# A change to a kernel

A Trainium2 kernel in raw Bass. Each change is traced through the code before it is run; then its result is given, and at the end why.

## The inputs

From the reference program:

~~~python
D_MODEL = 1024
BATCH = 1
SEQ = 256
DEPTH = 2
DEC_BATCH = 8
DEC_SEQ = 1
PAST_LEN = 1024
PAGE_SIZE = 128
N_POOL_LAYERS = (DEPTH + 1) // 2
N_NSA_LAYERS = DEPTH // 2
POOL_WINDOWS = (2, 4, 8, 16)
N_POOL_GROUPS = len(POOL_WINDOWS)
POOL_GROUP = D_MODEL // N_POOL_GROUPS
POOL_BUF = max(POOL_WINDOWS) - 1
N_HEADS = 16
HEAD_DIM = D_MODEL // N_HEADS
N_KV_HEADS = 4
GQA = N_HEADS // N_KV_HEADS
CMP_BLOCK = 32
SLC_BLOCK = 64
SLC_TOPK = 16
WINDOW = 512
Q_BLOCK = 64
N_BRANCH = 3
KV_W = N_KV_HEADS * HEAD_DIM
Q_W = N_HEADS * HEAD_DIM
NSA_IN_COLS = Q_W + 6 * KV_W + N_BRANCH * N_HEADS
FORCE_BONUS = 1000.0
D_FF = 3584
N_EXPERTS = 8
TOP_K = 2
EPS = 1e-6
NEG = -1e30
kernel_name = 'pool_nsa_hybrid_decode_step'
_drawn_inputs = setup_inputs
def setup_inputs(seed: int = 0) -> dict:
    key = jax.random.key(seed)
    k = jax.random.split(key, 24)
    f32 = jnp.float32
    n_pages = PAST_LEN // PAGE_SIZE
    n_used = DEC_BATCH * n_pages
    n_phys = n_used + n_used // 4
    win_buf = min(WINDOW, PAST_LEN)
    def nrm(kk, shape, s):
        return jax.random.normal(kk, shape, f32) * s
    page_table = jax.random.permutation(k[5], n_phys)[:n_used].astype(jnp.int32).reshape(DEC_BATCH, n_pages)
    return {
        'x_prompt': nrm(k[0], (BATCH, SEQ, D_MODEL), 1.0),
        'x_sample': nrm(k[1], (DEC_BATCH, DEC_SEQ, D_MODEL), 1.0),
        'state_pool': nrm(k[2], (N_POOL_LAYERS, DEC_BATCH, POOL_BUF, D_MODEL), 1.0),
        'cache_kv': nrm(k[3], (N_NSA_LAYERS, n_phys, PAGE_SIZE, 4, N_KV_HEADS, HEAD_DIM), 1.0),
        'state_win': nrm(k[4], (N_NSA_LAYERS, DEC_BATCH, win_buf, 2, N_KV_HEADS, HEAD_DIM), 1.0),
        'page_table': page_table,
        'norm_mix': 1.0 + nrm(k[6], (DEPTH, D_MODEL), 0.05),
        'w_pool': nrm(k[7], (N_POOL_LAYERS, N_POOL_GROUPS, POOL_GROUP, POOL_GROUP), POOL_GROUP ** -0.5),
        'pool_scale': 0.5 + nrm(k[8], (N_POOL_LAYERS, D_MODEL), 0.05),
        'w_nsa_in': nrm(k[9], (N_NSA_LAYERS, D_MODEL, NSA_IN_COLS), D_MODEL ** -0.5),
        'w_cmp_k': (1.0 + nrm(k[10], (N_NSA_LAYERS, CMP_BLOCK, N_KV_HEADS), 0.1)) / CMP_BLOCK,
        'w_cmp_v': (1.0 + nrm(k[11], (N_NSA_LAYERS, CMP_BLOCK, N_KV_HEADS), 0.1)) / CMP_BLOCK,
        'w_nsa_out': nrm(k[12], (N_NSA_LAYERS, Q_W, D_MODEL), Q_W ** -0.5),
        'norm_ffn': 1.0 + nrm(k[13], (DEPTH, D_MODEL), 0.05),
        'w_ffn_gate': nrm(k[14], (N_POOL_LAYERS, D_MODEL, D_FF), D_MODEL ** -0.5),
        'w_ffn_up': nrm(k[15], (N_POOL_LAYERS, D_MODEL, D_FF), D_MODEL ** -0.5),
        'w_ffn_down': nrm(k[16], (N_POOL_LAYERS, D_FF, D_MODEL), D_FF ** -0.5),
        'w_router': nrm(k[17], (N_NSA_LAYERS, D_MODEL, N_EXPERTS), D_MODEL ** -0.5),
        'w_moe_gate': nrm(k[18], (N_NSA_LAYERS, N_EXPERTS, D_MODEL, D_FF), D_MODEL ** -0.5),
        'w_moe_up': nrm(k[19], (N_NSA_LAYERS, N_EXPERTS, D_MODEL, D_FF), D_MODEL ** -0.5),
        'w_moe_down': nrm(k[20], (N_NSA_LAYERS, N_EXPERTS, D_FF, D_MODEL), D_FF ** -0.5),
        'norm_final': 1.0 + nrm(k[21], (D_MODEL,), 0.05),
    }
def setup_inputs(seed=0):
    import zlib
    import numpy as np
    out = dict(_drawn_inputs(seed))
    spreads = {}
    factors = {'w_cmp_k': 8.0, 'w_cmp_v': 6.163}
    for name, (base, spread) in spreads.items():
        noise = np.random.default_rng([zlib.crc32(name.encode()), seed]).standard_normal(out[name].shape)
        drawn = base * np.exp(spread * noise) if base else spread * noise
        out[name] = __import__('jax').numpy.asarray(drawn.astype(out[name].dtype))
    for name, factor in factors.items():
        out[name] = (out[name] * factor).astype(out[name].dtype)
    return out
~~~

## The kernel

This version passes the check below. Parts that the changes do not touch are left out, as marked.

~~~python
from contextlib import ExitStack
import numpy as np
import concourse.bass as bass
from concourse import mybir
F32 = mybir.dt.float32
I32 = mybir.dt.int32
ALU = mybir.AluOpType
ACT = mybir.ActivationFunctionType
AX = mybir.AxisListType.X
P = 128
D = 1024
NC = D // P
TP = 256
TS = 8
T = TP + TS
EPS = 1e-6
NEG = -1e30
POOL_WINDOWS = (2, 4, 8, 16)
POOL_BUF = 15
NH, NKV, GQA, HD = 16, 4, 4, 64
KVW = NKV * HD
QW = NH * HD
PAST = 1024
PAGE = 128
NPAGE = PAST // PAGE
CMP = 32
NCMP_P = TP // CMP
NCMP_D = PAST // CMP
SLC = 64
NSLC_D = PAST // SLC
WIN = 512
FORCE = 1000.0
SCALE = HD ** -0.5
DFF = 3584
NE = 8
FG = 512
NG = DFF // FG
FS = FG // P
NSLOT = 7
TILE = NC * FG
TT = T // 3
CT = 32
NT = 3
CAP = NT * CT
NTC = 3
MAXI = NE + 8
EXPERT_TILES = 3 * NG
USES_BEFORE = 4
LOOP0 = NE - 1
MOE_ORDER = [(0, 0), (1, 0)] + [x for g in range(1, NG) for x in ((0, g), (1, g), (2, g - 1))] + [(2, NG - 1)]
SLOPES = np.exp2(-8.0 * np.arange(1, NH + 1, dtype=np.float32) / NH).astype(np.float32)
# ... lines 52 to 69 left out
    kp, g, k2 = np.arange(2)[:, None, None], np.arange(4)[None, :, None], np.arange(2)[None, None, :]
# ... lines 71 to 91 left out
def const_columns():
    at, cols = 0, {}
    for name, a in constants().items():
        cols[name] = (at, a.shape[1])
        at += a.shape[1]
    return cols, at
class Steps:
    def __init__(self, eng, sem):
        self.eng, self.sem, self.n, self.per, self.it = eng, sem, 0, 0, None
    def __call__(self, ins):
        ins.then_inc(self.sem, 1)
        self.n += 1
    def settle(self):
        if self.it is None:
            self.eng.wait_ge(self.sem, self.n)
        else:
            self.eng.wait_ge(self.sem, self.it * self.per + self.n)
    def loop(self, it, per):
        self.it, self.per, self.start = it, per, self.n
    def end(self):
        assert self.n - self.start == self.per, (self.n - self.start, self.per)
        self.it = None
def bc(ap, axis, n):
    shape = list(ap.shape)
    shape.insert(axis, n)
    return ap.unsqueeze(axis).to_broadcast(shape)
def build(nc, x_prompt, x_sample, state_pool, cache_kv, state_win, page_table, norm_mix, w_pool, pool_scale,
# ... lines 119 to 123 left out
    with ctx:
        def sb(name, shape, dt=F32):
            return ctx.enter_context(nc.sbuf_tensor(name, shape, dt))
        def sem(name):
            return ctx.enter_context(nc.semaphore(name))
        mm = nc.tensor.matmul
        tr = nc.tensor.transpose
# ... lines 131 to 133 left out
        def K(name, rows=P):
            a, n = cols[name]
            return cst[0:rows, a:a + n]
# ... lines 137 to 153 left out
        AR = 15800
        arena = sb("arena", [P, AR])
        banks = ctx.enter_context(nc.psum_tensor("banks", [P, 8, 512], F32))
        def carve(base, *sizes):
            out, at = [], 0
            for n in sizes:
                out.append(base[:, at:at + n])
                at += n
            assert at <= base.shape[1], (at, base.shape)
            return out
# ... lines 164 to 185 left out
        KC_, VC_, KS_, VS_, KW_, VW_ = range(6)
# ... lines 187 to 198 left out
        KPART_SLOT = (5, 6, 0, 1, 2, 0)
        kpart = [ring[:, KPART_SLOT[p], :].rearrange("p (i c n) -> p i c n", i=4, c=4) for p in range(6)]
        V_BUF = (3, 5, 6, 1, 2, 0, 3, 1)
# ... lines 202 to 206 left out
        picked = arena[:, 4752:4752 + 512]
        cmp_rows = vcz_f.rearrange("p (m d) -> p m d", m=2 * TS)
        KT = kt_f.rearrange("p (s i t) -> p s i t", s=2, i=4)
        vcT = vcT_f.rearrange("p (b a n) -> p b a n", b=TS, a=2)
        kcT = kcT_f.rearrange("p (b a n) -> p b a n", b=TS, a=2)
        PR_f, PT_f = carve(ring[:, (Q_SLOT0 + 1) % NSLOT, :], 4 * 512, 4 * 512)
        odn = sc_w[:, 0:2 * KVW].rearrange("p (b n) -> p b n", b=2)
        PR = PR_f.rearrange("p (s r t) -> p s r t", s=4, r=2)
        PT = PT_f.rearrange("p (s t) -> p s t", s=4)
        pst = pst_f.rearrange("p (s n r) -> p s n r", s=4, n=4)
        NEG_MAX, SUM, INV_SUM, WEIGHT = range(4)
# ... lines 218 to 248 left out
        xt_ps, xt_act, xt_dve, st_ps, st_sb, vec_ps, vec_sb, wkT_ps, wkT_sb, wb_ready = (
            sem(n) for n in ("xt_ps", "xt_act", "xt_dve", "st_ps", "st_sb", "vec_ps", "vec_sb", "wkT_ps", "wkT_sb",
                             "wb_ready"))
        sq_ready, ms_ready, rms_ready, h_ready = (sem(n) for n in ("sq_ready", "ms_ready", "rms_ready", "h_ready"))
        po_ps, po_sb, pooled, mixed, pool_added = (sem(n) for n in ("po_ps", "po_sb", "pooled", "mixed", "pool_added"))
        gu_ps, silu_done, hid_done, down_ps, ffn_added = (sem(n) for n in (
            "gu_ps", "silu_done", "hid_done", "down_ps", "ffn_added"))
        proj_ps, proj_act, proj_dve, nat_ps, nat_act, nat_dve, gates_ps, gate_e, gates_ready = (sem(n) for n in (
            "proj_ps", "proj_act", "proj_dve", "nat_ps", "nat_act", "nat_dve", "gates_ps", "gate_e", "gates_ready"))
        qz_zero, qz_ready, cp_ready, vcp_ps, vcp_sb, rep_ps, vcz_ready, cs_ps, cs_in, cs_exp, cs_w, pcT_ps, pcT_sb = (
            sem(n) for n in ("qz_zero", "qz_ready", "cp_ready", "vcp_ps", "vcp_sb", "rep_ps", "vcz_ready", "cs_ps",
                             "cs_in", "cs_exp", "cs_w", "pcT_ps", "pcT_sb"))
        kt_ps, kt_act, kt_dve, sc_done, comp_ps, comp_read, picked_all, xc_ps, kc_sb, kc_used = (sem(n) for n in (
            "kt_ps", "kt_act", "kt_dve", "sc_done", "comp_ps", "comp_read", "picked_all", "xc_ps", "kc_sb", "kc_used"))
        dec_read, dec_max, dec_exp, imp_in, imp_ps, gd_ps, dprob = (sem(n) for n in (
            "dec_read", "dec_max", "dec_exp", "imp_in", "imp_ps", "gd_ps", "dprob"))
        ps_ps, ps_in, ps_max, ps_exp, pw_ready, pt_ps, pt_sb, pv_done, o_sb = (sem(n) for n in (
            "ps_ps", "ps_in", "ps_max", "ps_exp", "pw_ready", "pt_ps", "pt_sb", "pv_done", "o_sb"))
        vcn_ps, vcn_sb, pdt_ps, pdt_sb, od_ps, od_sb, wo_ps, wo_added = (sem(n) for n in (
            "vcn_ps", "vcn_sb", "pdt_ps", "pdt_sb", "od_ps", "od_sb", "wo_ps", "wo_added"))
        xn_ps, xn_act, xn_dve, lg_ps, top_gap, top_exp, sel_ready, pos_ps, table_ready = (sem(n) for n in (
            "xn_ps", "xn_act", "xn_dve", "lg_ps", "top_gap", "top_exp", "sel_ready", "pos_ps", "table_ready"))
        P_ready, G_ready, xe_ps, xe_sb, mgu_ps, msilu, mhid, mt_ps, mt_sb, mdn_ps = (sem(n) for n in (
            "P_ready", "G_ready", "xe_ps", "xe_sb", "mgu_ps", "msilu", "mhid", "mt_ps", "mt_sb", "mdn_ps"))
        gt_ps, gt_sb, yn_sb, so_ps, so_added, yt_ps, yt_act, yt_dve, y_stored = (sem(n) for n in (
            "gt_ps", "gt_sb", "yn_sb", "so_ps", "so_added", "yt_ps", "yt_act", "yt_dve",
            "y_stored"))
# ... lines 276 to 282 left out
        N_PROJ = 21
        ROUNDS = 12
        def slot_view(s, shape):
            if shape == "up":
                return ring[:, s, :].rearrange("p (c f) -> p c f", c=NC)
            return ring[:, s, :].rearrange("p (q n) -> p q n", q=FS)
        def extra(s):
            return 16 if s in (O_TILE0 % NSLOT, (O_TILE0 + 1) % NSLOT) else 0
        def wait_tile(eng, t):
            eng.wait_ge(tile_in[t % NSLOT], 16 * (t // NSLOT + 1) + (16 if t >= O_TILE0 else 0))
        def wait_expert_tile(eng, i, j):
            s, u = j % NSLOT, j // NSLOT
            eng.wait_ge(tile_in[s], i * (16 * 3) + (16 * (USES_BEFORE + u + 1) + extra(s)))
        def ffn_tile(wg, wu, wd, j):
            g, kind = divmod(j, 3)
            if kind < 2:
                w = (wg, wu)[kind]
                return w.rearrange("(c p) f -> p c f", p=P)[:, :, g * FG:(g + 1) * FG], "up"
            return wd.rearrange("(q p) n -> p q n", p=P)[:, g * FS:(g + 1) * FS, :], "down"
        def part_value(p):
            return 16 * (4 if p == 2 else 8 if p == 5 else 16)
        def vb_value(b):
            return 16 * 9 * (1 + (V_BUF[b] in V_BUF[:b]))
        GCOL = QW + 6 * KVW
# ... lines 307 to 309 left out
        def _(sp):
# ... lines 311 to 317 left out
            for g in range(4):
                sp.dma_start(wpool[:, g], w_pool[0, g].rearrange("(c p) e -> p c e", p=P)).then_inc(wpool_in, 16)
            def load_pages(b, half, dst, c0, c1, done):
                for n in range(4):
                    at = b * NPAGE + half * 4 + n
                    pid = sp.value_load(pages[0:1, at:at + 1], min_val=0, max_val=cache_kv.shape[1] - 1)
                    src = cache_kv[0, bass.ds(pid, 1)].rearrange("o t s k d -> (o t) (s k d)")
                    sp.dma_start(dst[:, n], src[:, c0:c1]).then_inc(done, 16)
            def key_part(p):
                for i in range(4):
                    b = 2 * i + p // 3
                    if p % 3 < 2:
                        load_pages(b, p % 3, kpart[p][:, i], 2 * KVW, 3 * KVW, kp_in[KPART_SLOT[p]])
                    else:
                        sp.dma_start(kpart[p][:, i], state_win[0, b, :, 0].rearrange("(c p) k d -> p c (k d)", p=P)
                                     ).then_inc(kp_in[KPART_SLOT[p]], 16)
            def values(b):
                buf, done = vbuf[b], vb_in[V_BUF[b]]
                for half in range(2):
                    load_pages(b, half, buf[:, half * 1024:(half + 1) * 1024].rearrange("p (n c) -> p n c", n=4),
                               3 * KVW, 4 * KVW, done)
                sp.dma_start(buf[:, 2048:3072].rearrange("p (c n) -> p c n", c=4),
                             state_win[0, b, :, 1].rearrange("(c p) k d -> p c (k d)", p=P)).then_inc(done, 16)
            def out_tile(n):
                t = O_TILE0 + n
                for k2 in range(2):
                    r0 = (2 * n + k2) * GQA * HD
                    sp.dma_start(slot_view(t % NSLOT, "down")[HD * k2:HD * (k2 + 1)],
                                 w_nsa_out[0, r0:r0 + GQA * HD].rearrange("(g d) n -> d g n", d=HD)
                                 ).then_inc(tile_in[t % NSLOT], 16)
            for t in range(EXPERT_TILES + 5):
# ... lines 349 to 374 left out
                if NSLOT <= t < NSLOT + 2 * TS:
# ... lines 376 to 380 left out
                    if m >= 3:
                        sp.wait_ge(comp_ps, m - 2)
                    load_pages(m // 2, m % 2, stage[m % 3], 0, 2 * KVW, stage_in[m % 3])
            sp.wait_ge(gu_ps, FS * NG)
# ... lines 385 to 391 left out
            values(0)
            sp.wait_ge(kt_ps, 8 * 3)
            key_part(5)
            for b in range(1, 6):
                sp.wait_ge(kt_ps, 8 * (1, 2, 4, 5, 6)[b - 1])
                values(b)
            sp.wait_ge(od_ps, 1)
# ... lines 399 to 404 left out
            def expert_tile(i, j, weights):
                s = j % NSLOT
                if j >= NSLOT:
                    kind, g = MOE_ORDER[j - NSLOT]
                    sp.wait_ge((mgu_ps, mgu_ps, mdn_ps)[kind], i * NG + (g + 1))
                elif not isinstance(i, int) or i > 0:
                    kind, g = MOE_ORDER[j + 2 * NSLOT]
                    sp.wait_ge((mgu_ps, mgu_ps, mdn_ps)[kind], (i - 1) * NG + (g + 1))
                kind, g = MOE_ORDER[j]
                src, shape = ffn_tile(*weights, 3 * g + kind)
                sp.dma_start(slot_view(s, shape), src).then_inc(tile_in[s], 16)
# ... lines 416 to 424 left out
            def dyn(w, e):
                return w[0, bass.ds(e, 1)].rearrange("o a b -> (o a) b")
# ... lines 427 to 447 left out
        def _(gp):
# ... lines 449 to 462 left out
            gp.memset(kcz_f, 0.0).then_inc(qz_zero, 1)
            gp.wait_ge(nat_act, 5)
            gp.wait_ge(nat_dve, 4)
            for j in range(2):
                rows = slice(j * P, (j + 1) * P)
# ... lines 468 to 476 left out
        def _(pe):
            def norm_sums(k):
                for c in range(NC):
                    pe.wait_ge(sq_ready, NC * k + c + 1)
                    last = mm(banks[:, 0, 0:T], ones, sq[:, c], start=(c == 0), stop=(c == NC - 1))
                last.then_inc(ms_ready, 1)
            def h_chunk(k, c):
                pe.wait_ge(h_ready, NC * k + c + 1)
            def keep_clock(n, bank):
                for _ in range(n):
                    mm(banks[:, bank, :], ones, cst[:, 0:512], start=True, stop=True)
# ... lines 488 to 490 left out
            for c in range(NC):
                for j in range(2):
                    tr(banks[:, c, j * P:(j + 1) * P], x_nat[:, j, c * P:(c + 1) * P], ident)
                tr(banks[:, c, TP:T], xs_nat[0:TS, c * P:(c + 1) * P], ident[0:TS, 0:TS]).then_inc(xt_ps, 1)
            pe.wait_ge(vecs_in, 6 * 16)
            pe.wait_ge(xt_dve, 3)
            tr(banks[:, 2, 0:48], vec_rows[:, :], ident[0:48, 0:48]).then_inc(vec_ps, 1)
            norm_sums(0)
            n_state = TS * POOL_BUF
# ... lines 500 to 528 left out
            def compress_half(m):
                pe.wait_ge(stage_in[m % 3], 64 * (m // 3 + 1))
                if m == 0:
                    pe.wait_ge(wb_ready, 1)
                else:
                    pe.wait_ge(comp_read, m)
                for n in range(4):
                    last = mm(banks[32 * n:32 * (n + 1), 7, :], wb[:, :, :].rearrange("p q x -> p (q x)"), stage[m % 3][:, n],
                              start=True, stop=True)
                last.then_inc(comp_ps, 1)
            def dense_up(g):
                for s in range(FS):
# ... lines 541 to 619 left out
            for w in range(9):
# ... lines 621 to 624 left out
                if w >= 4:
                    pe.wait_ge(nat_dve if w % 2 else nat_act, (w - 4) // 2 + 1)
                for c in range(4):
                    last = tr(banks[0:rows, 4 + w % 4, c * P:(c + 1) * P], zkv[:, 4 * quad + c, j * P:j * P + rows],
                              ident)
                last.then_inc(nat_ps, 1)
            pe.wait_ge(proj_act, 11)
            pe.wait_ge(nat_dve, 3)
            for j in range(3):
                rows = P if j < 2 else TS
                last = tr(banks[0:rows, 5, 48 * j:48 * (j + 1)], gz[0:48, j * P:j * P + rows], ident[0:48, 0:48])
            last.then_inc(gates_ps, 1)
            pe.wait_ge(proj_act, 10)
            pe.wait_ge(proj_dve, 10)
            mm(banks[:, 2, 0:KVW], K("blk_of", NCMP_P), vcn_p[0:NCMP_P, :], start=True, stop=True).then_inc(rep_ps, 1)
            pe.wait_ge(picked_all, 1)
            pe.wait_ge(nat_act, 5)
            pe.wait_ge(nat_dve, 4)
            for b in range(TS):
                last = tr(banks[:, 6 + b // 4, P * (b % 4):P * (b % 4 + 1)],
                          cmp_rows[:, 2 * b:2 * b + 2].rearrange("p m d -> p (m d)"), ident)
                if b % 4 == 3:
                    last.then_inc(xc_ps, 1)
            pe.wait_ge(qz_ready, 1)
            for r, kind in enumerate((KS_, KW_)):
                for a in range(2):
                    mm(banks[:, 3, TS * r:TS * (r + 1)], qa[:, a], zkv[:, 2 * kind + a, TP:T],
                       start=(r == 0 and a == 0), stop=(a == 1), skip_group_check=True)
            pe.wait_ge(nat_act, 5)
            pe.wait_ge(gate_e, 1)
            def prompt_compressed():
                for a in range(2):
                    for g in range(GQA):
                        for i in range(2):
                            at = 256 + ((a * GQA + g) * 2 + i) * 2 * NCMP_P
                            last = mm(banks[:, 3, at:at + 2 * NCMP_P], qT[:, a, g, i * P:(i + 1) * P],
                                      kcz[:, a].rearrange("p k n -> p (k n)"), start=True, stop=True)
                last.then_inc(cs_ps, 1)
            def compressed_scores():
                pe.wait_ge(kc_sb, 16)
                for j in range(2):
                    for a in range(2):
                        for i in range(4):
                            b, rows = 2 * i + j, slice(32 * i, 32 * (i + 1))
                            last = mm(banks[rows, 3, 32:32 + NCMP_D], qz[:, a, b, rows], kcT[:, b, a],
                                      start=False, stop=(j == 1 and a == 1), skip_group_check=True)
                last.then_inc(kc_used, 1)
            def key_round(r):
                p, a = divmod(r, 2)
                if a == 0:
                    pe.wait_ge(kp_in[KPART_SLOT[p]], part_value(p))
                for i in range(4):
                    if r:
                        pe.wait_ge(kt_dve if i % 2 else kt_act, 2 * (r - 1) + i // 2 + 1)
                    for c in range(4):
                        last = tr(banks[:, 4 + i, P * c:P * (c + 1)], kpart[p][:, i, c, P * a:P * (a + 1)], ident)
                    last.then_inc(kt_ps, 1)
            def score_round(r):
                p, a = divmod(r, 2)
                j, piece = divmod(p, 3)
                pe.wait_ge(kt_act, 2 * (r + 1))
                pe.wait_ge(kt_dve, 2 * (r + 1))
                if r == 4:
                    pe.wait_ge(vcz_ready, 2)
                for i in range(4):
                    rows = slice(32 * i, 32 * (i + 1))
                    last = mm(banks[rows, piece, :], qz[:, a, 2 * i + j, rows], KT[:, r % 2, i], start=(j == 0 and a == 0),
                              stop=(j == 1 and a == 1), skip_group_check=True)
                last.then_inc(sc_done, 1)
            pe.wait_ge(nat_act, 4)
            pe.wait_ge(nat_dve, 4)
            compressed_scores()
            prompt_compressed()
            for r in range(ROUNDS):
                key_round(r)
                if r:
                    score_round(r - 1)
            score_round(ROUNDS - 1)
            pe.wait_ge(cs_w, 1)
            for i in range(2):
                last = tr(banks[:, 7, P * i:P * (i + 1)], pcp_f[:, P * i:P * (i + 1)], ident)
            last.then_inc(pcT_ps, 1)
            pe.wait_ge(gates_ready, 1)
            mm(banks[:, 6, 64:112], K("spread_b", TS), gn[0:TS, 2, :], start=True, stop=True).then_inc(gd_ps, 1)
            pe.wait_ge(dec_read, 1)
# ... lines 710 to 717 left out
            def where(pair):
                m, i = divmod(pair, 2)
                a, g = divmod(m, GQA)
                return m, a, g, i
            def prompt_scores(pair):
                m, a, g, i = where(pair)
                for r, kind in enumerate((KS_, KW_)):
                    for k2 in range(2):
                        if pair and r == 0:
                            pe.wait_ge(ps_in, 2 * pair - 1 + k2)
                        half = slice(HD * k2, HD * (k2 + 1))
                        last = mm(banks[:, 4 + k2, 256 * r:256 * r + P * (i + 1)], qT[half, a, g, i * P:(i + 1) * P],
                                  zkv[half, 2 * kind + a, 0:P * (i + 1)], start=True, stop=True)
                        if r == 1:
                            last.then_inc(ps_ps, 1)
            def prompt_transposes(pair):
                m, a, g, i = where(pair)
                for k2 in range(2):
                    n = 2 * pair + k2
                    pe.wait_ge(pw_ready, n + 1)
                    if pair:
                        pe.wait_ge(pt_sb, n - 1)
                    for r in range(2):
                        for t in range(i + 1):
                            at = (r * (i + 1) + t) * P
                            last = tr(banks[:, 2 + k2, at:at + P], PR[:, n % 4, r, t * P:(t + 1) * P], ident)
                    last.then_inc(pt_ps, 1)
# ... lines 745 to 783 left out
            def decode_outputs(pair):
                for b in (2 * pair, 2 * pair + 1):
                    pe.wait_ge(od_nat, 2 * pair + 2)
                    for a in range(2):
                        at = KVW + 32 * (b % 2) + NH * a
                        last = tr(banks[:, 6 + pair % 2, at:at + NH], odn[0:NH, b % 2, P * a:P * (a + 1)], ident[0:NH, 0:NH])
                    last.then_inc(odt_ps, 1)
# ... lines 791 to 855 left out
            def gather():
                for c in range(NC):
                    for j in range(NTC):
                        last = mm(banks[:, 1 + 2 * (c // 4), (c % 4) * CAP:(c % 4 + 1) * CAP],
                                  xn[0:TT, j, c * P:(c + 1) * P], Pm[0:TT, j, :], start=(j == 0), stop=(j == NTC - 1))
                last.then_inc(xe_ps, 1)
# ... lines 862 to 870 left out
            def gate_at(k):
                q = (k + 2) % 4
                return slice(CT * q, CT * (q + 1)), slice(256 * (k // 4), 256 * (k // 4 + 1))
            def up_at(k):
                q = k % 4
                return slice(CT * q, CT * (q + 1)), slice(256 * (k // 4), 256 * (k // 4 + 1))
# ... lines 877 to 899 left out
            def item_turn(i, first, g):
                pe.wait_ge(mhid, i * (2 * NG) + 2 * (g + 1))
                if g == 0 and not first:
                    pe.wait_ge(so_added, i * NC + 5)
                for f in range(2):
                    tr(banks[:, 6 + g % 2, P * f:P * (f + 1)], mhn[:, g % 2, P * f:P * (f + 1)], ident)
                for f in range(2):
                    last = tr(banks[:, 6 + g % 2, 256 + 64 * f:256 + 64 * (f + 1)],
                              mhn[0:64, g % 2, 256 + P * f:256 + P * (f + 1)], ident[0:64, 0:64])
                last.then_inc(mt_ps, 1)
            def hidden(g, q, t):
                h, f = divmod(q, 2)
                at = P * f + CT * (2 * t + h) if t < 2 else 256 + 64 * f + CT * h
                return mh[:, g % 2, at:at + CT]
# ... lines 914 to 928 left out
            OUT_BANKS = (6, 7, 1, 3)
            def scatter(i):
                pe.wait_ge(gt_sb, i + 1)
                pe.wait_ge(yn_sb, i * 6 + 6)
                for c in range(NC):
                    if c >= 4:
                        pe.wait_ge(so_added, i * NC + (NC + c - 3))
                    mm(banks[:, OUT_BANKS[c % 4], 0:T], ynat[0:CAP, c * P:(c + 1) * P], GT[0:CAP, :],
                       start=True, stop=True).then_inc(so_ps, 1)
# ... lines 938 to 968 left out
        def _(act):
            fn = nc.scalar.activation
            def norm(k, added=None, base=0):
                for c in range(NC):
                    if added is None:
                        act.wait_ge(xt_act if c % 2 else xt_dve, c // 2 + 1)
                    else:
                        act.wait_ge(added, base + (c + 1))
                    fn(sq[:, c], xT[:, c], ACT.Square).then_inc(sq_ready, 1)
                act.wait_ge(ms_ready, k + 1)
                fn(rms[:, :], banks[:, 0, 0:T], ACT.Sqrt, bias=eps[:, 0:1], scale=1.0 / D).then_inc(rms_ready, 1)
            for c in range(1, NC, 2):
                act.wait_ge(xt_ps, c + 1)
                nc.scalar.copy(xT[:, c], banks[:, c, 0:T]).then_inc(xt_act, 1)
            act.wait_ge(eps_ready, 1)
            norm(0)
            for hf in range(2):
                act.wait_ge(st_ps, hf + 1)
                nc.scalar.copy(stT_f[:, 480 * hf:480 * (hf + 1)], banks[:, 1 + 2 * hf, 0:480]).then_inc(st_sb, 1)
            for hf in range(2):
                act.wait_ge(po_ps, hf + 1)
                nc.scalar.copy(pool_out[0:POOL_BUF + TS, 512 * hf:512 * (hf + 1)],
                               banks[0:POOL_BUF + TS, 5 + hf, :]).then_inc(po_sb, 1)
            norm(1, pool_added)
            for u in range(FS * NG):
# ... lines 994 to 998 left out
            for n in range(0, N_PROJ, 2):
                act.wait_ge(proj_ps, n + 1)
                if n < 12:
                    nc.scalar.copy(zkv[:, n], banks[:, n % 4, 0:T]).then_inc(proj_act, 1)
                elif n < 20:
                    nc.scalar.mul(qT[:, (n - 12) // GQA, (n - 12) % GQA], banks[:, n % 4, 0:T], SCALE).then_inc(proj_act, 1)
                else:
                    nc.scalar.copy(gz[0:48, :], banks[0:48, n % 4, 0:T]).then_inc(proj_act, 1)
            for w in range(0, 9, 2):
                act.wait_ge(nat_ps, w + 1)
                j, quad = divmod(w, 3)
                dst = kvn[:, j, 512 * quad:512 * (quad + 1)] if j < 2 else kvs[0:TS, 512 * quad:512 * (quad + 1)]
                nc.scalar.copy(dst, banks[0:(P if j < 2 else TS), 4 + w % 4, :]).then_inc(nat_act, 1)
            act.wait_ge(gates_ps, 1)
            fn(gn[:, 0:2], banks[:, 5, 0:96].rearrange("p (j n) -> p j n", j=2), ACT.Exp, scale=-1.0)
            fn(gn[0:TS, 2], banks[0:TS, 5, 96:144], ACT.Exp, scale=-1.0).then_inc(gate_e, 1)
            for r in range(ROUNDS):
                for i in (0, 2):
                    act.wait_ge(kt_ps, 4 * r + i + 1)
                    if r >= 2:
                        act.wait_ge(sc_done, r - 1)
                    nc.scalar.copy(KT[:, r % 2, i], banks[:, 4 + i, :]).then_inc(kt_act, 1)
                if r == 4:
                    act.wait_ge(cs_in, 1)
                    fn(pcp_f, pcp_f, ACT.Exp).then_inc(cs_exp, 1)
            act.wait_ge(pcT_ps, 1)
            nc.scalar.copy(pcT, banks[:, 7, 0:TP]).then_inc(pcT_sb, 1)
            act.wait_ge(dec_max, 1)
            fn(sc_c, sc_c, ACT.Exp, bias=sm[:, 0:1], accum_out=sm[:, 3:4]).then_inc(dec_exp, 1)
# ... lines 1028 to 1034 left out
            for q, dst in enumerate((PsT_f[:, 0:512], PsT_f[:, 512:1024], PwT_f)):
                act.wait_ge(pdt_ps, q + 1)
                nc.scalar.copy(dst, banks[:, q, :]).then_inc(pdt_sb, 1)
            act.wait_ge(pdt_ps, 4)
            nc.scalar.copy(PcT[0:NCMP_D, :], banks[0:NCMP_D, 3, 0:P]).then_inc(pdt_sb, 1)
            nc.scalar.copy(PnT_f[0:TS, :], banks[0:TS, 3, P:3 * P]).then_inc(pdt_sb, 1)
            for p in range(18):
                if p < 16:
# ... lines 1043 to 1049 left out
                if 1 <= p < 17:
                    width = 2 * P * ((p - 1) % 2 + 1)
                    for q in (2 * p - 2, 2 * p - 1):
                        act.wait_ge(pt_ps, q + 1)
                        if q >= 4:
                            act.wait_ge(pv_done, q - 3)
                        nc.scalar.copy(PT[:, q % 4, 0:width], banks[:, 2 + q % 2, 0:width]).then_inc(pt_sb, 1)
                if p >= 4 and p % 4 == 0:
                    for b in (p // 2 - 2, p // 2 - 1):
                        rows = slice(32 * (b % 2), 32 * (b % 2) + NH)
                        act.wait_ge(od_ps, b + 1)
                        if b >= 2:
                            act.wait_ge(odt_ps, b - 1)
                        nc.scalar.copy(odn[0:NH, b % 2, :], banks[rows, 6 + (b // 2) % 2, 0:KVW]).then_inc(od_nat, 1)
            norm(3, wo_added)
            for w in range(0, 6, 2):
                act.wait_ge(xn_ps, w + 1)
                nc.scalar.copy(xn[0:TT, w // 2, 0:512], banks[0:TT, w, :]).then_inc(xn_act, 1)
            act.wait_ge(top_gap, 1)
            fn(one[0:TT, 6:9], one[0:TT, 6:9], ACT.Exp).then_inc(top_exp, 1)
            def xe_copies():
                for hf in range(2):
                    nc.scalar.copy(xe[:, 4 * hf:4 * hf + 4].rearrange("p c s -> p (c s)"),
                                   banks[:, 1 + 2 * hf, 0:4 * CAP]).then_inc(xe_sb, 1)
            act.wait_ge(table_ready, 1)
            count = act.value_load(n_items[0:1, 0:1], min_val=NE, max_val=MAXI)
            act.wait_ge(xe_ps, 1)
            xe_copies()
            def turned(i, first, g):
                act.wait_ge(mt_ps, i * NG + (g + 1))
                if g >= 2:
                    act.wait_ge(mdn_ps, i * NG + (g - 1))
                elif g == 0 and not first:
                    act.wait_ge(mdn_ps, i * NG)
                nc.scalar.copy(mh[:, g % 2], banks[:, 6 + g % 2, 0:FS * CAP]).then_inc(mt_sb, 1)
            def item(i, first):
                for g in range(NG):
# ... lines 1087 to 1097 left out
                for hf in range(2):
                    nc.scalar.copy(ynat[0:64, 512 * hf:512 * (hf + 1)], banks[64 * hf:64 * (hf + 1), 4, :]).then_inc(yn_sb, 1)
                for h in range(4):
                    q = (h + 2) % 4
                    nc.scalar.copy(ynat[64:96, 256 * h:256 * (h + 1)], banks[CT * q:CT * (q + 1), 5, 0:256]).then_inc(yn_sb, 1)
            for i in range(LOOP0):
                item(i, i == 0)
# ... lines 1105 to 1107 left out
            for w in range(0, 6, 2):
                act.wait_ge(yt_ps, w // 2 + 1)
                rows = P if w < 4 else TS
                nc.scalar.copy(yout[0:rows, w // 2, 0:512], banks[0:rows, w, :]).then_inc(yt_act, 1)
        @block.vector
        def _(dve):
            V = nc.vector
            tt, ts, stt, red = V.tensor_tensor, V.tensor_scalar, V.scalar_tensor_tensor, V.tensor_reduce
            step = Steps(dve, dve_steps)
            def norm(k, v):
                dve.wait_ge(rms_ready, k + 1)
                step(V.reciprocal(rstd[:, :], rms[:, :]))
                step.settle()
                for c in range(NC):
                    stt(hT[:, c], xT[:, c], vecT[:, v, c:c + 1], rstd[:, :], ALU.mult, ALU.mult).then_inc(h_ready, 1)
# ... lines 1123 to 1161 left out
            def dense_adds(g):
                for d in range(NC):
                    u = NC * g + d
                    dve.wait_ge(down_ps, u + 1)
                    if g:
                        dve.wait_ge(ffn_added, u - NC + 1)
                    tt(xT[:, d], banks[:, 4 + u % 3, 0:T], xT[:, d], ALU.add).then_inc(ffn_added, 1)
            def pick_own(m):
                dve.wait_ge(comp_ps, m + 1)
                tt(picked.rearrange("p (x d) -> p x d", x=8), banks[:, 7, :].rearrange("p (x d) -> p x d", x=8),
                   bc(K("own_sk"), 2, HD), ALU.mult).then_inc(comp_read, 1)
                dve.wait_ge(comp_read, m + 1)
                step(red(cmp_rows[:, m], picked.rearrange("p (x d) -> p d x", x=8), AX, ALU.add))
                step.settle()
            for g in range(NG + 1):
                if g == 1:
                    dve.wait_ge(wkT_ps, 1)
                    V.tensor_copy(wkT[:, :, :, :].rearrange("p a s c -> p (a s c)"), banks[:, 4, 0:128]).then_inc(wkT_sb, 1)
                    tt(wb[:, :, :], bc(wn[:, :, :].rearrange("p s k -> p (s k)"), 1, 4), bc(K("quarter"), 2, 8), ALU.mult
                       ).then_inc(wb_ready, 1)
                if g < NG:
                    for s in range(FS):
                        u = FS * g + s
# ... lines 1185 to 1187 left out
                        if g >= 2 and s == 0:
                            dve.wait_ge(down_ps, NC * (g - 1))
                        tt(hid[:, g % 2, s], sg[:, u % 2], banks[:, 2 + u % 2, 0:T], ALU.mult).then_inc(hid_done, 1)
                    if g >= 2:
                        pick_own(3 * g - 4)
                if g:
                    dense_adds(g - 1)
                    if g < NG:
                        pick_own(3 * g - 3)
            V.tensor_copy(picked[:, 0:1], picked[:, 0:1]).then_inc(picked_all, 1)
            dve.wait_ge(ffn_added, NC * NG)
            norm(2, V_MIX1)
            def order_queries(q):
                wait_tile(dve, Q_TILE0 + q)
                src = slot_view(Q_SLOT0 + q, "up").rearrange("p c (k g d) -> p c k g d", k=2, g=GQA)
                dst = wq[q].rearrange("p (c g k d) -> p c g k d", c=NC, g=GQA, k=2)
                if q:
                    dve.wait_ge(wq_ready, 2)
                for k2 in range(2):
                    V.tensor_copy(dst[:, :, :, k2, :], src[:, :, k2]).then_inc(wq_ready, 1)
            dve.wait_ge(qz_zero, 3)
            def compress_prompt():
# ... lines 1210 to 1238 left out
            for w in range(1, 9, 2):
                dve.wait_ge(nat_ps, w + 1)
                j, quad = divmod(w, 3)
                dst = kvn[:, j, 512 * quad:512 * (quad + 1)] if j < 2 else kvs[0:TS, 512 * quad:512 * (quad + 1)]
                V.tensor_copy(dst, banks[0:(P if j < 2 else TS), 4 + w % 4, :]).then_inc(nat_dve, 1)
            dve.wait_ge(proj_act, 10)
            dve.wait_ge(proj_dve, 10)
# ... lines 1246 to 1262 left out
            def compressed_softmax():
                dve.wait_ge(cs_ps, 1)
                for i in range(2):
                    for a in range(2):
                        pcv, cbv = (v.rearrange("p (i a k g n) -> p i a k g n", i=2, a=2, k=2, g=GQA)[:, i, a]
                                    for v in (pcp_f, K("cmp_bias")))
                        bkv = banks[:, 3, 256:512].rearrange("p (a g i k n) -> p a i k g n", a=2, g=GQA, i=2, k=2)[:, a, i]
                        step(tt(pcv, bkv, cbv, ALU.add))
                step.settle()
                step(red(spread[:, 0:32], pc3, AX, ALU.max))
                step.settle()
                tt(pc3, pc3, bc(spread[:, 0:32], 2, NCMP_P), ALU.subtract).then_inc(cs_in, 1)
            def repeat_values():
                dve.wait_ge(rep_ps, 1)
                for a in range(2):
                    src = bc(banks[:, 2, P * a:P * (a + 1)].rearrange("p (k d) -> p k d", k=2), 1, GQA)
                    mask = bc(K("head_of")[:, 8 * a:8 * (a + 1)].rearrange("p (g k) -> p g k", g=GQA), 3, HD)
                    tt(vcz[:, 4 * a:4 * (a + 1)].rearrange("p g (k d) -> p g k d", k=2), src, mask, ALU.mult
                       ).then_inc(vcz_ready, 1)
            def compressed_weights():
# ... lines 1283 to 1285 left out
                step.settle()
                step(red(spread[:, 0:32], pc3, AX, ALU.add))
                step.settle()
                step(ts(spread[:, 0:32], spread[:, 0:32], 1e-30, None, ALU.max))
                step.settle()
                step(V.reciprocal(spread[:, 32:64], spread[:, 0:32]))
                step.settle()
                step(tt(spread[:, 0:32].rearrange("p (i h) -> p i h", i=2),
                        spread[:, 32:64].rearrange("p (i h) -> p i h", i=2), gn[:, 0:2, 0:NH], ALU.mult))
                step.settle()
                tt(pc3, pc3, bc(spread[:, 0:32], 2, NCMP_P), ALU.mult).then_inc(cs_w, 1)
            def compressed_columns():
                for q in range(2):
                    dve.wait_ge(xc_ps, q + 1)
                    for hf in range(2):
                        v = banks[HD * hf:HD * (hf + 1), 6 + q, :].rearrange("p (b n s a k) -> p b a n s k", b=4, n=16, s=2, a=2)
                        for k2 in range(2):
                            for dst, s in ((kcT, 0), (vcT, 1)):
                                for b in range(4):
                                    last = V.tensor_copy(dst[HD * k2:HD * (k2 + 1), 4 * q + b, :, 16 * hf:16 * (hf + 1)],
                                                         v[:, b, :, :, s, k2])
                                last.then_inc(kc_sb, 1)
            compressed_columns()
            repeat_values()
            for r in range(ROUNDS):
                for i in (1, 3):
                    dve.wait_ge(kt_ps, 4 * r + i + 1)
                    if r >= 2:
                        dve.wait_ge(sc_done, r - 1)
                    V.tensor_copy(KT[:, r % 2, i], banks[:, 4 + i, :]).then_inc(kt_dve, 1)
                if r == 1:
                    compressed_softmax()
                if r == 6:
                    compressed_weights()
            def head(n):
                m, r = divmod(n, 4)
                a, g = divmod(m, GQA)
                i, k2 = divmod(r, 2)
                return (2 * a + k2) * GQA + g, i
            def prompt_max(n):
                hd, i = head(n)
                width = P * (i + 1)
                dve.wait_ge(ps_ps, n + 1)
                if n >= 4:
                    dve.wait_ge(pt_ps, n - 3)
                stt(PR[:, n % 4, :, 0:width], bc(K("dist_p")[:, TP - width:TP], 1, 2), float(SLOPES[hd]),
                    banks[:, 4 + n % 2, :].rearrange("p (r t) -> p r t", r=2)[:, :, 0:width], ALU.mult, ALU.add
                    ).then_inc(ps_in, 1)
                dve.wait_ge(ps_in, n + 1)
                red(pst[:, n % 4, NEG_MAX], PR[:, n % 4, :, 0:width], AX, ALU.max, negate=True).then_inc(ps_max, 1)
            dve.wait_ge(sc_done, ROUNDS)
            dve.wait_ge(kc_used, 1)
            slope = K("slope")
            for hf in range(2):
# ... lines 1340 to 1350 left out
            dve.wait_ge(dec_read, 1)
            red(sm[:, 0:1], sc_c, AX, ALU.max, negate=True).then_inc(dec_max, 1)
            dve.wait_ge(gd_ps, 1)
            step(tt(gd, banks[:, 6, 64:112].rearrange("p (r h) -> p r h", r=3), bc(K("is_head"), 1, 3), ALU.mult))
# ... lines 1355 to 1362 left out
            step.settle()
            red(sm16[:, 0:NSLC_D], sc_c.rearrange("p (j r) -> p j r", r=SLC // CMP), AX, ALU.add).then_inc(imp_in, 1)
            dve.wait_ge(imp_ps, 1)
            step(tt(sm16[:, 16:32], banks[:, 6, 0:NSLC_D], K("forced"), ALU.add))
# ... lines 1367 to 1378 left out
            step(red(sm[:, 1:2], sc_s, AX, ALU.max, negate=True))
            red(sm[:, 2:3], sc_w, AX, ALU.max, negate=True).then_inc(dec_max, 1)
            prompt_max(0)
            prompt_max(1)
# ... lines 1383 to 1393 left out
            def prompt_weights(n):
                hd, i = head(n)
                width = P * (i + 1)
                o = n % 4
                dve.wait_ge(ps_exp, n + 1)
                step(V.reciprocal(pst[:, o, INV_SUM], pst[:, o, SUM]))
                step.settle()
                step(tt(pst[:, o, WEIGHT], pst[:, o, INV_SUM],
                        gn[:, i, NH:3 * NH].rearrange("p (r h) -> p r h", r=2)[:, :, hd], ALU.mult))
                step.settle()
                tt(PR[:, o, :, 0:width], PR[:, o, :, 0:width], bc(pst[:, o, WEIGHT], 2, width), ALU.mult
                   ).then_inc(pw_ready, 1)
# ... lines 1406 to 1431 left out
            R = slice(0, TT)
# ... lines 1433 to 1497 left out
            def code_of(i):
                return dve.value_load(items[0:1, i:i + 1] if isinstance(i, int) else items[0:1, bass.ds(i, 1)],
                                      min_val=0, max_val=3 * NE - 1)
            def places(code):
                for j in range(NTC):
                    last = ts(Pm[R, j], K("iota_s", TT), posc[R, j, bass.ds(code, 1)], None, ALU.is_equal)
                last.then_inc(P_ready, 1)
            places(code_of(0))
            def weighted_places(code):
                for j in range(NTC):
                    last = ts(Gm[R, j], K("iota_s", TT), posc[R, j, bass.ds(code, 1)],
                              gxc[R, j, bass.ds(code, 1)], ALU.is_equal, ALU.mult)
                last.then_inc(G_ready, 1)
            def scattered(i):
                for c in range(NC):
                    dve.wait_ge(so_ps, i * NC + (NC + c + 1))
                    tt(xT[:, c], banks[:, (6, 7, 1, 3)[c % 4], 0:T], xT[:, c], ALU.add).then_inc(so_added, 1)
# ... lines 1515 to 1541 left out
INPUTS = ["x_prompt", "x_sample", "state_pool", "cache_kv", "state_win", "page_table", "norm_mix", "w_pool",
          "pool_scale", "w_nsa_in", "w_cmp_k", "w_cmp_v", "w_nsa_out", "norm_ffn", "w_ffn_gate", "w_ffn_up",
          "w_ffn_down", "w_router", "w_moe_gate", "w_moe_up", "w_moe_down", "norm_final"]
OUTPUTS = [(1, TP, D), (TS, 1, D), (1, 1, POOL_BUF, D), (1, TS, POOL_BUF, D), (1, 1, TP, 4, NKV, HD),
           (1, TS, 1, 4, NKV, HD), (1, 1, TP, 2, NKV, HD), (1, TS, WIN, 2, NKV, HD)]
def kernel(**inputs):
# ... lines 1548 to 1551 left out
    for name in INPUTS:
        a = np.ascontiguousarray(inputs[name])
        arrays["in_" + name] = a
        args.append(nc.dram_tensor("in_" + name, a.shape, mybir.dt.from_np(a.dtype), kind="ExternalInput").ap())
    table = np.concatenate(list(constants().values()), axis=1)
    arrays["in_consts"] = table
    args.append(nc.dram_tensor("in_consts", table.shape, F32, kind="ExternalInput").ap())
    for i, shape in enumerate(OUTPUTS):
        args.append(nc.dram_tensor(f"out_{i}", shape, F32, kind="ExternalOutput").ap())
# ... lines 1561 to 1564 left out
~~~

## The check

Each version is built for the chip and then run in the instruction-level simulator with its race detector on. The run must end, and the outputs must be finite and agree with the reference within bounds. A version can fail by a data race, a semaphore race, a deadlock, NaN or inf, wrong values, a read of memory that it has not written, or a refusal by the build. The simulator fills memory that was never written with NaN and refuses most reads of bytes that still belong to an earlier tile.

## Change 1, to the kernel above

~~~diff
--- before.py
+++ after.py
@@ -258,8 +258,8 @@
         qz_zero, qz_ready, cp_ready, vcp_ps, vcp_sb, rep_ps, vcz_ready, cs_ps, cs_in, cs_exp, cs_w, pcT_ps, pcT_sb = (
             sem(n) for n in ("qz_zero", "qz_ready", "cp_ready", "vcp_ps", "vcp_sb", "rep_ps", "vcz_ready", "cs_ps",
                              "cs_in", "cs_exp", "cs_w", "pcT_ps", "pcT_sb"))
-        kt_ps, kt_act, kt_dve, sc_done, comp_ps, comp_read, picked_all, xc_ps, kc_sb, kc_used = (sem(n) for n in (
-            "kt_ps", "kt_act", "kt_dve", "sc_done", "comp_ps", "comp_read", "picked_all", "xc_ps", "kc_sb", "kc_used"))
+        kt_ps, kt_act, kt_dve, sc_done, comp_ps, comp_read, picked_all, xc_ps, kc_act, kc_dve, kc_used = (sem(n) for n in (
+            "kt_ps", "kt_act", "kt_dve", "sc_done", "comp_ps", "comp_read", "picked_all", "xc_ps", "kc_act", "kc_dve", "kc_used"))
         dec_read, dec_max, dec_exp, imp_in, imp_ps, gd_ps, dprob = (sem(n) for n in (
             "dec_read", "dec_max", "dec_exp", "imp_in", "imp_ps", "gd_ps", "dprob"))
         ps_ps, ps_in, ps_max, ps_exp, pw_ready, pt_ps, pt_sb, pv_done, o_sb = (sem(n) for n in (
@@ -637,11 +637,9 @@
             pe.wait_ge(proj_act, 10)
             pe.wait_ge(proj_dve, 10)
             mm(banks[:, 2, 0:KVW], K("blk_of", NCMP_P), vcn_p[0:NCMP_P, :], start=True, stop=True).then_inc(rep_ps, 1)
-            pe.wait_ge(picked_all, 1)
-            pe.wait_ge(nat_act, 5)
-            pe.wait_ge(nat_dve, 4)
+            pe.wait_ge(picked_all, 2 * TS)
             for b in range(TS):
-                last = tr(banks[:, 6 + b // 4, P * (b % 4):P * (b % 4 + 1)],
+                last = tr(banks[:, b // 4, P * (b % 4):P * (b % 4 + 1)],
                           cmp_rows[:, 2 * b:2 * b + 2].rearrange("p m d -> p (m d)"), ident)
                 if b % 4 == 3:
                     last.then_inc(xc_ps, 1)
@@ -661,7 +659,8 @@
                                       kcz[:, a].rearrange("p k n -> p (k n)"), start=True, stop=True)
                 last.then_inc(cs_ps, 1)
             def compressed_scores():
-                pe.wait_ge(kc_sb, 16)
+                pe.wait_ge(kc_act, 4)
+                pe.wait_ge(kc_dve, 4)
                 for j in range(2):
                     for a in range(2):
                         for i in range(4):
@@ -684,6 +683,10 @@
                 j, piece = divmod(p, 3)
                 pe.wait_ge(kt_act, 2 * (r + 1))
                 pe.wait_ge(kt_dve, 2 * (r + 1))
+                if r == 0:
+                    pe.wait_ge(kc_act, 8)
+                if r == 2:
+                    pe.wait_ge(kc_dve, 8)
                 if r == 4:
                     pe.wait_ge(vcz_ready, 2)
                 for i in range(4):
@@ -693,11 +696,12 @@
                 last.then_inc(sc_done, 1)
             pe.wait_ge(nat_act, 4)
             pe.wait_ge(nat_dve, 4)
-            compressed_scores()
             prompt_compressed()
             for r in range(ROUNDS):
                 key_round(r)
-                if r:
+                if r == 0:
+                    compressed_scores()
+                else:
                     score_round(r - 1)
             score_round(ROUNDS - 1)
             pe.wait_ge(cs_w, 1)
@@ -1012,6 +1016,13 @@
             act.wait_ge(gates_ps, 1)
             fn(gn[:, 0:2], banks[:, 5, 0:96].rearrange("p (j n) -> p j n", j=2), ACT.Exp, scale=-1.0)
             fn(gn[0:TS, 2], banks[0:TS, 5, 96:144], ACT.Exp, scale=-1.0).then_inc(gate_e, 1)
+            act.wait_ge(xc_ps, 1)
+            for dst, x in ((kcT, 0), (vcT, 1)):
+                for hf in range(2):
+                    v = banks[HD * hf:HD * (hf + 1), 0, :].rearrange("p (b n s a k) -> p b a n s k", b=4, n=16, s=2, a=2)
+                    for k2 in range(2):
+                        nc.scalar.copy(dst[HD * k2:HD * (k2 + 1), 0:4, :, 16 * hf:16 * (hf + 1)], v[:, :, :, :, x, k2]
+                                       ).then_inc(kc_act, 1)
             for r in range(ROUNDS):
                 for i in (0, 2):
                     act.wait_ge(kt_ps, 4 * r + i + 1)
@@ -1168,11 +1179,12 @@
                     tt(xT[:, d], banks[:, 4 + u % 3, 0:T], xT[:, d], ALU.add).then_inc(ffn_added, 1)
             def pick_own(m):
                 dve.wait_ge(comp_ps, m + 1)
+                if m:
+                    dve.wait_ge(picked_all, m)
                 tt(picked.rearrange("p (x d) -> p x d", x=8), banks[:, 7, :].rearrange("p (x d) -> p x d", x=8),
                    bc(K("own_sk"), 2, HD), ALU.mult).then_inc(comp_read, 1)
                 dve.wait_ge(comp_read, m + 1)
-                step(red(cmp_rows[:, m], picked.rearrange("p (x d) -> p d x", x=8), AX, ALU.add))
-                step.settle()
+                red(cmp_rows[:, m], picked.rearrange("p (x d) -> p d x", x=8), AX, ALU.add).then_inc(picked_all, 1)
             for g in range(NG + 1):
                 if g == 1:
                     dve.wait_ge(wkT_ps, 1)
@@ -1194,7 +1206,6 @@
                     dense_adds(g - 1)
                     if g < NG:
                         pick_own(3 * g - 3)
-            V.tensor_copy(picked[:, 0:1], picked[:, 0:1]).then_inc(picked_all, 1)
             dve.wait_ge(ffn_added, NC * NG)
             norm(2, V_MIX1)
             def order_queries(q):
@@ -1295,16 +1306,13 @@
                 step.settle()
                 tt(pc3, pc3, bc(spread[:, 0:32], 2, NCMP_P), ALU.mult).then_inc(cs_w, 1)
             def compressed_columns():
-                for q in range(2):
-                    dve.wait_ge(xc_ps, q + 1)
+                dve.wait_ge(xc_ps, 2)
+                for dst, x in ((kcT, 0), (vcT, 1)):
                     for hf in range(2):
-                        v = banks[HD * hf:HD * (hf + 1), 6 + q, :].rearrange("p (b n s a k) -> p b a n s k", b=4, n=16, s=2, a=2)
+                        v = banks[HD * hf:HD * (hf + 1), 1, :].rearrange("p (b n s a k) -> p b a n s k", b=4, n=16, s=2, a=2)
                         for k2 in range(2):
-                            for dst, s in ((kcT, 0), (vcT, 1)):
-                                for b in range(4):
-                                    last = V.tensor_copy(dst[HD * k2:HD * (k2 + 1), 4 * q + b, :, 16 * hf:16 * (hf + 1)],
-                                                         v[:, b, :, :, s, k2])
-                                last.then_inc(kc_sb, 1)
+                            V.tensor_copy(dst[HD * k2:HD * (k2 + 1), 4:8, :, 16 * hf:16 * (hf + 1)], v[:, :, :, :, x, k2]
+                                          ).then_inc(kc_dve, 1)
             compressed_columns()
             repeat_values()
             for r in range(ROUNDS):
~~~

### Trace

1. Hunks in order.
- Semaphores: `kc_sb` becomes `kc_act` and `kc_dve`.
- PE: `picked_all` wait goes from 1 to 16; the `nat_act` 5 and `nat_dve` 4 waits go; the `cmp_rows` transposes move from banks 6, 7 to banks 0, 1.
- `compressed_scores`: waits `kc_act` 4 and `kc_dve` 4 instead of `kc_sb` 16.
- `score_round`: adds `kc_act` 8 at r = 0, `kc_dve` 8 at r = 2.
- PE order: `compressed_scores()` moves behind `prompt_compressed()` and `key_round(0)`; bank 3.
- ScalarE: eight new copies from bank 0 into `kcT`, `vcT` for b 0:4, each incrementing `kc_act`.
- `pick_own`: waits `picked_all >= m`; the reduce increments `picked_all`; `step` and `settle` go.
- The dummy copy that incremented `picked_all` goes.
- `compressed_columns`: eight VectorE copies from bank 1 for b 4:8, each incrementing `kc_dve`.

2. Does `picked_all` reach 16? The printed calls are `pick_own(3 * g - 4)` for g = 2..6, giving 2, 5, 8, 11, 14, and `pick_own(3 * g - 3)` for g = 1..6, giving 0, 3, 6, 9, 12, 15. That is 11 calls. `cmp_rows` has `m=2 * TS` = 16 rows and all are transposed in the passing code; also `dve.wait_ge(comp_read, m + 1)` for m = 2 needs an earlier call with m = 1. The calls for 1, 4, 7, 10, 13 therefore lie in left-out lines 1185 to 1187, within the same g as 3g - 4 and before it. The order is 0, 1, 2, ... 15, and the count ends at 16 = `2 * TS`. No deadlock from this wait.

3. Reuse of `picked`. Call m writes `picked` with `tt` after `dve.wait_ge(picked_all, m)`, which is met only when reduce m - 1, the previous reader, has completed. m = 0 has no earlier reader; m = 1 waits 1; m = 15 waits 15. The read after write is held by `dve.wait_ge(comp_read, m + 1)`. After the last reduce no VectorE wait on `picked_all` 16 is printed; which tensors later reuse `arena[:, 4752:5264]` depends on carves in left-out lines. `Steps` counts its own increments, so dropping a `step` keeps `settle` values consistent.

4. Are banks 0 and 1 free for the transposes? The projections land in `banks[:, n % 4, 0:T]`. Bank 0 holds n = 0, 4, ... 20, all even, so all are read by ScalarE; n = 20 is the eleventh `proj_act` increment, and PE has passed `pe.wait_ge(proj_act, 11)`. Bank 1 holds n = 1, 5, ... 17, which ScalarE's `range(0, N_PROJ, 2)` skips; PE has passed `pe.wait_ge(proj_dve, 10)`, the count of odd n below 21. Both banks are drained. The removed waits guarded banks 6 and 7 (`4 + w % 4`). Bank 4 was last read at w = 8, and `pe.wait_ge(nat_act, 5)` still stands before `key_round(0)`; banks 5 to 7 are covered by `gate_e` 1 and `nat_dve` 4.

5. Later writers of banks 0 and 1. `score_round(r)` writes `banks[rows, piece, :]` with piece = (r // 2) % 3: r = 0, 1 give bank 0, r = 2, 3 bank 1, r = 4 bank 2. All eight ScalarE copies precede r = 0 through `kc_act` 8, and all eight VectorE copies precede r = 2 through `kc_dve` 8. ScalarE reads bank 0 after `xc_ps` 1 while PE writes bank 1, a different bank. The first score matmul on each bank has `start=True`, so the bits left by the transposes are cleared.

6. `compressed_scores` reads `kcT[:, b, a]` for b = 0..7. In both engines the loop `((kcT, 0), (vcT, 1))` issues the four `kcT` copies first (hf 0, 1 by k2 0, 1), covering partitions 0:128 and columns 0:32. The Trainium skill, page "PSUM — Partial Sum Buffer", states that the ScalarE and VectorE queues are strict FIFO; four increments thus stand for the `kcT` copies. The reader of `vcT` is in left-out lines; PE has passed both counts of 8 by r = 2. Cycle check: ScalarE's copies need `xc_ps` 1, issued before `key_round(0)`, and precede its `kt_ps` waits. `key_round(0)` waits only on DMA. No cycle.

7. Written-bits of bank 3 under the new order. The earlier matmuls into columns 0:16 start with `start=True` on all 128 partitions. `prompt_compressed` then runs 16 matmuls with `start=True` into columns 256:512, each clearing the bits of the whole bank. Columns 0:16 are complete (`stop=(a == 1)`) and keep their data. `compressed_scores` uses `start=False` on columns 32:64: bits are clear, so j = 0, a = 0 overwrites and the three later matmuls per quadrant add. The values hold.

8. Access order on bank 3. Before the change `cs_ps` was incremented after the `compressed_scores` matmuls, so the VectorE read in `compressed_softmax` followed them. Now `cs_ps` fires earlier. The read happens at r == 1, after `dve.wait_ge(kt_ps, 4 * 1 + 3 + 1)` = 8. `kt_ps` 5..8 come from `key_round(1)`, issued after `compressed_scores()`. The Trainium skill, page "TensorE: Matmul & The Clock Gate", states that matmuls end in program order, and a transpose is a matmul. `kt_ps` 8 therefore closes the bank conflict.

9. Shapes of the new operands. `v` is `p b a n s k` with b=4, a=2, n=16, s=2, k=2 (512 columns). Before, `v[:, b, :, :, s, k2]` left p, a, n: two free dims. Now `v[:, :, :, :, x, k2]` leaves p, b, a, n: three free dims, with steps 128, 2, 8 and counts 4, 2, 16. The destination is [64, 4, 2, 16] with steps 64, 32, 1. Shapes match. For VectorE, `tt(pcv, bkv, cbv, ALU.add)` already has three free dims on a single input, `bkv`. For ScalarE, the Trainium skill, page "SBUF — State Buffer", describes a 4-D operand layout for compute engines, ScalarE included; whether the activation instruction takes three free dims it does not say, so a small build risk stays open.

10. Partitions. With hf = 0, k2 = 1 ScalarE reads PSUM partitions 0:64 and writes SBUF 64:128; hf = 1, k2 = 0 is the reverse. The unchanged `nc.scalar.copy(ynat[0:64, ...], banks[64 * hf:64 * (hf + 1), 4, :])` shifts by 64 on the same engine, with quadrant-aligned starts. Each copy has one input, fp32, written to SBUF. The eight destinations per engine are disjoint, and the two engines split on b. The carve of `kcT_f` and `vcT_f` is in left-out lines, so an earlier tenant of those bytes cannot be checked; ScalarE writes behind `xc_ps` 1, the same wait that VectorE used for b 0:4.

11. Weighing. No printed line gives a certain fault. The riskiest new access is the VectorE read of bank 3 beside the moved `compressed_scores` matmuls, closed by `dve.wait_ge(kt_ps, 8)`. Next are the score writes into banks 0 and 1, closed by `kc_act` 8 and `kc_dve` 8. The remaining risks are an unseen earlier VectorE user of the `kcT`, `vcT` bytes that `xc_ps` does not cover, and refusal of the three-dim ScalarE copy. The forecast is a pass.

Verdict before the run: it passes the check (chance of passing: 72 in 100).

### Result

The version passed the check. It also gave the right result on a Trainium2 chip.

## Why change 1 passed

A near version failed with a data race:

~~~text
PsumBankConflict: PSUM bank conflict (core 0): DVE READ(banks) and the earlier Activation READ(banks) both use PSUM bank 0, partitions 0-31, and nothing orders them: the earlier instruction is Activation instruction #83 and engine DVE is only synchronized with Activation instructions through #81.
Prior Instruction I-15358 : ACT TensorCopy out=[dt.float32@ring_set+1850880:[[28672, 64], [32, 8], [1, 16]]] in=[dt.float32@banks_set+5:[[4096, 64], [128, 4], [2, 2], [8, 16]]]  update:S[vc_sb]++1
[cut]
~~~

From that version to this one (the hunks that bear on the fault; one other is left out):

~~~diff
--- before.py
+++ after.py
@@ -660,5 +660,6 @@
                 last.then_inc(cs_ps, 1)
             def compressed_scores():
-                pe.wait_ge(kc_sb, 8)
+                pe.wait_ge(kc_act, 4)
+                pe.wait_ge(kc_dve, 4)
                 for j in range(2):
                     for a in range(2):
@@ -684,5 +685,7 @@
                 pe.wait_ge(kt_dve, 2 * (r + 1))
                 if r == 0:
-                    pe.wait_ge(vc_sb, 8)
+                    pe.wait_ge(kc_act, 8)
+                if r == 2:
+                    pe.wait_ge(kc_dve, 8)
                 if r == 4:
                     pe.wait_ge(vcz_ready, 2)
@@ -1014,11 +1017,11 @@
             fn(gn[:, 0:2], banks[:, 5, 0:96].rearrange("p (j n) -> p j n", j=2), ACT.Exp, scale=-1.0)
             fn(gn[0:TS, 2], banks[0:TS, 5, 96:144], ACT.Exp, scale=-1.0).then_inc(gate_e, 1)
-            for q in range(2):
-                act.wait_ge(xc_ps, q + 1)
+            act.wait_ge(xc_ps, 1)
+            for dst, x in ((kcT, 0), (vcT, 1)):
                 for hf in range(2):
-                    v = banks[HD * hf:HD * (hf + 1), q, :].rearrange("p (b n s a k) -> p b a n s k", b=4, n=16, s=2, a=2)
+                    v = banks[HD * hf:HD * (hf + 1), 0, :].rearrange("p (b n s a k) -> p b a n s k", b=4, n=16, s=2, a=2)
                     for k2 in range(2):
-                        nc.scalar.copy(vcT[HD * k2:HD * (k2 + 1), 4 * q:4 * q + 4, :, 16 * hf:16 * (hf + 1)],
-                                       v[:, :, :, :, 1, k2]).then_inc(vc_sb, 1)
+                        nc.scalar.copy(dst[HD * k2:HD * (k2 + 1), 0:4, :, 16 * hf:16 * (hf + 1)], v[:, :, :, :, x, k2]
+                                       ).then_inc(kc_act, 1)
             for r in range(ROUNDS):
                 for i in (0, 2):
@@ -1304,11 +1307,11 @@
                 tt(pc3, pc3, bc(spread[:, 0:32], 2, NCMP_P), ALU.mult).then_inc(cs_w, 1)
             def compressed_columns():
-                for q in range(2):
-                    dve.wait_ge(xc_ps, q + 1)
+                dve.wait_ge(xc_ps, 2)
+                for dst, x in ((kcT, 0), (vcT, 1)):
                     for hf in range(2):
-                        v = banks[HD * hf:HD * (hf + 1), q, :].rearrange("p (b n s a k) -> p b a n s k", b=4, n=16, s=2, a=2)
+                        v = banks[HD * hf:HD * (hf + 1), 1, :].rearrange("p (b n s a k) -> p b a n s k", b=4, n=16, s=2, a=2)
                         for k2 in range(2):
-                            V.tensor_copy(kcT[HD * k2:HD * (k2 + 1), 4 * q:4 * q + 4, :, 16 * hf:16 * (hf + 1)],
-                                          v[:, :, :, :, 0, k2]).then_inc(kc_sb, 1)
+                            V.tensor_copy(dst[HD * k2:HD * (k2 + 1), 4:8, :, 16 * hf:16 * (hf + 1)], v[:, :, :, :, x, k2]
+                                          ).then_inc(kc_dve, 1)
             compressed_columns()
             repeat_values()
~~~

The weak spot is the split of the evacuation of the transposed `cmp_rows` between ScalarE and VectorE. The deciding rule comes from the Trainium skill, page "PSUM — Partial Sum Buffer": two engines must not access one bank and quadrant at once, even when both only read and the columns differ. The message applies the same rule.

The near version split by content. ScalarE copied `vcT` and VectorE copied `kcT`, both from `banks[HD * hf:HD * (hf + 1), q, :]` behind the same `wait_ge(xc_ps, q + 1)`. For q = 0 and hf = 0 both read bank 0, partitions 0:64, with no wait between them. The message names I-15358, the ScalarE copy with `update:S[vc_sb]++1`; the VectorE party is likely the `kcT` copy in `compressed_columns`.

This version splits by bank. ScalarE reads only `banks[..., 0, :]` after `act.wait_ge(xc_ps, 1)`, and VectorE reads only `banks[..., 1, :]` after `dve.wait_ge(xc_ps, 2)`. The two engines share no bank in these copies. Each engine issues its four `kcT` copies first, so `kc_act` 4 and `kc_dve` 4 release `compressed_scores`. The score matmuls reuse bank 0 behind `pe.wait_ge(kc_act, 8)` at r = 0 and bank 1 behind `pe.wait_ge(kc_dve, 8)` at r = 2. In the earlier passing kernel VectorE alone evacuated these transposes, from banks 6 and 7.

The trace in hindsight. Steps 4, 5 and 8 decided the forecast by closing each access to banks 0, 1 and 3. The trace recorded ScalarE on bank 0 and VectorE on bank 1, but never tested reader against reader on one bank, the fault of the near version. Step 2 inferred the calls for m = 1, 4, 7, 10, 13 from left-out lines; the run ending confirms the count of 16. Steps 3, 6 and 10 left doubts in left-out lines, and the detector found no race there. The build and the chip run settle the step 9 doubt on the three-dim ScalarE copy.

To carry over. When the evacuation of PSUM is shared between ScalarE and VectorE, list the bank and quadrant that each engine reads: two readers of one bank and quadrant need a wait between them even on different columns. A split by bank avoids that, provided each bank's next matmul waits for that bank's reader.
